# A change to a kernel

A Trainium2 kernel in raw Bass. Each change is traced through the code before it is run; then its result is given, and at the end why.

## The inputs

From the reference program:

~~~python
D_MODEL = 1024
BATCH = 1
SEQ = 512
DEPTH = 2
CHUNK = 64
N_MIXERS = 2
EPS = 1e-6
MLA_HEADS = 8
QK_NOPE = 128
QK_ROPE = 64
V_HEAD = 128
Q_LORA = 384
KV_LORA = 256
ROPE_THETA = 10000.0
Q_BLOCK = 128
SSM_WIDTH = D_MODEL
SSM_GROUP = 16
SSM_GROUPS = SSM_WIDTH // SSM_GROUP
SSM_STATE = 64
DT_MIN = 1e-3
DT_MAX = 1e-1
D_FF = 2816
CONV_W = 3
N_MLA_LAYERS = (DEPTH + 1) // 2
N_SSM_LAYERS = DEPTH // 2
kernel_name = "hybrid_mla_s5_convffn_stream_encoder"
~~~

The reference program's inputs, by name, type and shape:

~~~text
x: float32 [1, 512, 1024]
positions: int32 [1, 512]
mla_w_a: float32 [1, 1024, 704]
mla_g_q: float32 [1, 384]
mla_g_kv: float32 [1, 256]
mla_w_uq: float32 [1, 384, 1536]
mla_w_ukv: float32 [1, 256, 2048]
mla_w_o: float32 [1, 1024, 1024]
ssm_w_in: float32 [1, 1024, 1024]
ssm_lambda_re: float32 [1, 64, 64]
ssm_lambda_im: float32 [1, 64, 64]
ssm_log_dt: float32 [1, 64]
ssm_b_re: float32 [1, 64, 64, 16]
ssm_b_im: float32 [1, 64, 64, 16]
ssm_c_re: float32 [1, 64, 16, 64]
ssm_c_im: float32 [1, 64, 16, 64]
ssm_d: float32 [1, 1024]
ssm_w_glu: float32 [1, 1024, 2048]
ffn_w_up: float32 [2, 1024, 5632]
ffn_conv_w: float32 [2, 3, 5632]
ffn_conv_b: float32 [2, 5632]
ffn_w_down: float32 [2, 2816, 1024]
g_mix: float32 [2, 1024]
g_ffn: float32 [2, 1024]
g_final: float32 [1024]
~~~

## The kernel

This version passes the check below. Parts that the changes do not touch are left out, as marked.

~~~python
from contextlib import ExitStack
import numpy as np
import concourse.bass as bass
from concourse import mybir
P = 128
D, S, DEPTH = 1024, 512, 2
KD = D // P
TT = S // P
EPS = 1e-6
CHUNK = 64
HEADS, NOPE, ROPE, VH = 8, 128, 64, 128
Q_LORA, KV_LORA = 384, 256
# ... lines 13 to 20 left out
LQ = S // 64
NK = S // LQ
NJ = KD
# ... lines 24 to 26 left out
RH = 3
# ... lines 28 to 38 left out
FR = mybir.dt.float32r
# ... lines 40 to 48 left out
FIRST = {}
# ... lines 50 to 52 left out
    FIRST[_n] = _b
    _b += _c
    PHASE_OF += [_n] * _c
NBLOCKS = _b
# ... lines 57 to 76 left out
UNIT_END.update({FIRST["uq"] + _c: 2 * HEADS + 2 * _c + 2 for _c in range(6)})
def _bank(b):
    n = PHASE_OF[b]
    i = b - FIRST[n]
    if n == "wa":
        return (0, 1, 6, 7, 4, 5)[i]
# ... lines 83 to 89 stand in the diff
        return (4, 7)[i]
    if b < FIRST["win"]:
        return (0, 1, 7)[(b - FIRST["wo"] - 2) % 3]
    return (7, 0, 1)[(b - FIRST["up10"]) % 3]
BANK = [_bank(b) for b in range(NBLOCKS)]
def bank_free(b):
    return max([WA_READ.get(c, nth(c)) for c in range(b) if BANK[c] == BANK[b]], default=0)
TILE0, SQ0 = {}, {}
_b = 0
for _n, _c in [("x", 8), ("c", 5), ("o", 8), ("n_wo", 8), ("h00", 8), ("h01", 8), ("h02", 6), ("n_dn02", 8),
               ("y", 8), ("n_glu", 8), ("h10", 8), ("h11", 8), ("h12", 6)]:
    TILE0[_n] = _b
    _b += _c
_b = 0
for _n, _c in [("x", 8), ("c", 5), ("n_wo", 8), ("n_dn02", 8), ("n_glu", 8), ("n_dn12", 8)]:
    SQ0[_n] = _b
    _b += _c
NORMS = ["x", "kv", "q", "n_wo", "n_dn02", "n_glu", "n_dn12"]
SQ_END = {"x": 8, "kv": 8 + KKV, "q": 13, "n_wo": 21, "n_dn02": 29, "n_glu": 37, "n_dn12": 45}
WIDTH = {"q": Q_LORA, "kv": KV_LORA}
FFN0 = range(FIRST["wo"], FIRST["win"])
# ... lines 111 to 115 left out
for _b in FFN0:
# ... lines 117 to 121 left out
    for _o in OPS_AT[_b]:
        if _o % MAT_OPS == MAT_OPS // 2 - 1:
            SPILL_AT[_b + 5] = ("O", _o // MAT_OPS)
        if _o % MAT_OPS == MAT_OPS - 1:
            _n = max(_b + 3, FIRST["up00"])
            while _n - FIRST[PHASE_OF[_n]] < 2:
                _n += 1
            MAT_AT[_n] = _o // MAT_OPS
# ... lines 130 to 136 stand in the diff
assert len(TURN_AT) == 2 * len(TURN_PIECES) and all(any(_o % 3 == 0 for _o in OPS_AT[_b]) for _b in TURN_AT)
def build(nc, d):
    ctx = ExitStack()
    with ctx:
        base = [(nc.sbuf_base + 63) // 64 * 64]
# ... lines 142 to 149 left out
        def sem(name):
            return ctx.enter_context(nc.semaphore(name))
        X = keep("X", [P, KD, S])
        g_at = base[0]
        GH = keep("GH", [P, KD, S], FR)
        GL = keep("GL", [P, KD, S], FR)
        ah_at = base[0]
        AH = keep("AH", [P, KD, S], FR)
        al_at = base[0]
        AL = keep("AL", [P, KD, S], FR)
        RAW = [keep(f"RAW{i}", [P, 8 * P]) for i in range(RW)]
        WH = [keep(f"WH{i}", [P, 8 * P], FR) for i in range(RH)]
        WL = [keep(f"WL{i}", [P, 8 * P], FR) for i in range(RH)]
# ... lines 163 to 171 left out
        STD = keep("STD", [P, TT])
# ... lines 173 to 205 left out
        FB, _ = place("FB", [P, S], F32, q_at + 2048 * 5)
        SSKV, _ = place("SSKV", [P, S], F32, q_at + 2048 * 4)
# ... lines 208 to 217 left out
        WARM, _ = place("WARM", [P, S], F32, at)
# ... lines 219 to 246 left out
        BRE, _ = place("BRE", [P, NQ, C], F32, gm_at)
        BIM, _ = place("BIM", [P, NQ, C], F32, gm_at + 2048)
        KP, at = place("KP", [P, C, 2 * LQ - 1], F32, at)
        KT, at = place("KT", [P, LQ, C * LQ], F32, at)
        U2, XR, XI, UB, Y2, YB, RT = ([None, None] for _ in range(7))
        U2 = [None] * 3
        TM, O2 = [None] * NJ, [None] * NJ
# ... lines 254 to 274 left out
        VAL, _ = place("VAL", [P, S], F32, A0)
        SIG, _ = place("SIG", [P, S], F32, A0 + 2048)
        bank = [ctx.enter_context(nc.psum_tensor(f"bank{i}", [P, S], F32)) for i in range(8)]
        OD = nc.dram_tensor("od_scratch", (NJ, P, 2, QJ * C * LQ), F32, kind="Internal").ap()
        KD_ = nc.dram_tensor("kd_scratch", (NJ, P, LQ, C * LQ), F32, kind="Internal").ap()
        UD = nc.dram_tensor("ud_scratch", (NJ, P, LQ, NK), F32, kind="Internal").ap()
        TD = nc.dram_tensor("td_scratch", (3, P, P), F32, kind="Internal").ap()
        YD = nc.dram_tensor("yd_scratch", (NJ, P, LQ, NK), F32, kind="Internal").ap()
        s_raw = [sem(f"raw{i}_loaded") for i in range(RW)]
        s_hi, s_lo, s_mm, s_ev = sem("w_hi"), sem("w_lo"), sem("block_done"), sem("bank_read")
        s_rawh, s_hih, s_loh = [sem("raw0_half"), sem("raw1_half")], sem("w_hi_half"), sem("w_lo_half")
        s_thi, s_act = sem("tile_hi"), sem("tile_lo")
        s_sq, s_ss = sem("squared"), sem("sq_summed")
        s_st, s_std, s_dg, s_bc, s_rstd = sem("stat"), sem("std"), sem("diag"), sem("bcast"), sem("rstd")
        s_x = [sem(f"x{k}_loaded") for k in range(KD)]
        s_par, s_tab, s_pos, s_const = sem("gain_loaded"), sem("tables_loaded"), sem("pos_loaded"), sem("const_made")
        s_sml, s_ang, s_trig = sem("lambda_loaded"), sem("angles"), sem("trig")
        s_ra, s_cs, s_tdw, s_tdr = sem("rotary_angles"), sem("rotary_trig"), sem("trig_written"), sem("trig_spread")
        s_tv, s_fb, s_un, s_uh = sem("latent_squares"), sem("factor_copied"), sem("unit_done"), sem("unit_hi")
        s_read = {"kq": sem("kq_read"), "v": sem("v_read"), "r": sem("rope_read")}
        s_rq, s_rh, s_qr = sem("rope_turned"), sem("rope_hi"), sem("rope_halves")
        s_den, s_b, s_bb, s_neg = sem("ssm_den"), sem("B_loaded"), sem("B_made"), sem("C_negated")
        s_swp = [sem("even_halves_swapped"), sem("odd_halves_swapped")]
        s_sc, s_mx, s_p, s_pn, s_pt, s_ptc, s_pv = (sem(n) for n in (
            "scores", "row_max", "exps", "probs", "probs_t", "probs_t_copied", "pv"))
        s_c, s_cv, s_sg, s_h = (sem(n) for n in ("tap2", "conv", "gate", "hidden"))
        s_spar, s_pw, s_wk, s_wcs = sem("s5_loaded"), sem("powers"), sem("turn_powers"), sem("turns")
        s_O, s_G, s_bbk, s_et, s_etc = sem("O"), sem("G"), sem("BBK"), sem("ET"), sem("ET_copied")
        s_kp, s_k0, s_kt, s_kw, s_ow = sem("KP"), sem("K0"), sem("KT"), sem("kd_written"), sem("od_written")
# ... lines 304 to 322 stand in the diff
                for j in LAST3 for h in range(2)}
        HALF_W = (slice(0, 4 * P), slice(4 * P, 8 * P))
        block = ctx.enter_context(nc.Block())
        def gain(kind, k):
            g0 = {"mix0": 0, "mix1": KD, "ffn0": 2 * KD, "ffn1": 3 * KD, "final": 4 * KD,
                  "q": 5 * KD, "kv": 5 * KD + KQ}[kind]
            return GAIN[:, g0 + k:g0 + k + 1]
        def span(name):
            return range(FIRST[name], FIRST[name] + BLOCKS[name])
        def cmaj(dram):
            return bass.AP(dram.tensor, dram.offset, [[NK, P], [C * LQ * NK, GJ], [1, NK]])
        @block.sync
        def _(sp):
            def load(b):
                if b >= NBLOCKS:
                    return
                name = PHASE_OF[b]
                if b >= RW:
                    sp.wait_ge(s_lo, b - RW + 1)
                n = UNITS[name] * P
                sp.dma_start(RAW[b % RW][:, :n], d["w_" + name][b - FIRST[name]]).then_inc(s_raw[b % RW], 16)
            def load_half(b, h):
                sp.dma_start(RAW[b][:, HALF_W[h]], d["w_wa"][b][:, HALF_W[h]]).then_inc((s_rawh if h == 0 else s_raw)[b], 16)
            def x_in(k):
                sp.dma_start(X[:, k, :], d["x"][k]).then_inc(s_x[k], 16)
# ... lines 348 to 385 left out
            def swap(k):
                if k == 0:
                    sp.wait_ge(s_ev, WA_READ[5])
# ... lines 389 to 397 left out
            for b in range(4, FIRST["win"] + 4):
                load(b)
# ... lines 400 to 413 left out
            def u_out(j):
                sp.wait_ge(s_ev, nth(FIRST["win"] + j))
                sp.dma_start(UD[j], UB[j % 2][:]).then_inc(s_uw, 16)
            def u_in(j):
                if j >= 3:
# ... lines 419 to 431 stand in the diff
                sp.wait_ge(s_kw, 16 * (j + 1))
                if j in PLACE_FREE:
                    sp.wait_ge(s_Y, PLACE_FREE[j])
                sp.dma_start(TM[j][:], bass.AP(k.tensor, k.offset, [[C * LQ, P], [C * LQ * P, GJ], [1, C * LQ]])
                             ).then_inc(s_tmr[j], 16)
            sp.wait_ge(s_act, TILE0["h02"] + THIRDS[2][1])
            for j in (0, 1, 6):
                lags_in(j)
# ... lines 440 to 462 stand in the diff
                    sp.wait_ge(s_fin, len(PARTS) * h + i + 1)
                    sp.dma_start(d["out"][k:e, :, HALF[h]].rearrange("k p s -> p k s"), X[:, k:e, HALF[h]]
                                 ).then_inc(s_out, 16)
            sp.wait_ge(s_out, 16 * 2 * len(PARTS))
        @block.scalar
        def _(act):
            act_ = nc.scalar.activation
            def hi(b):
                if b >= NBLOCKS:
# ... lines 472 to 478 stand in the diff
                elif b >= RH:
                    act.wait_ge(s_mm, nth(b - RH))
                act_(w_hi(b)[:, :n], RAW[b % RW][:, :n], ACT.Copy).then_inc(s_hi, 1)
            def std(norm):
                act.wait_ge(s_st, NORMS.index(norm) + 1)
                if norm in ("kv", "q"):
                    act.wait_ge(s_tv, NORMS.index(norm))
                act_(STD[:], MSQ[:] if norm in ("kv", "q") else bank[2][:, 0:TT], ACT.Sqrt, bias=EPST[:, 0:1],
                     scale=1.0 / WIDTH.get(norm, D)).then_inc(s_std, 1)
# ... lines 488 to 490 left out
            def x_hi(k):
                act.wait_ge(s_x[k], 16)
                act_(GH[:, k, :], X[:, k, :], ACT.Identity, scale=gain("mix0", k)).then_inc(s_thi, 1)
            def x_square(k):
                if k >= 2:
                    act.wait_ge(s_ss, k - 1)
                square(X[:, k, :], SQ[k % 2], "x", k)
            def latent_square(b, j, used):
                act.wait_ge(s_mm, nth(b))
                act.wait_ge(s_ss, used)
                square(bank[BANK[b]][:], SQ[j], "c", b)
            def latent_hi(b, j):
                act.wait_ge(s_ev, WA_READ[b])
                act_(AH[:, b, :], CT[j][:], ACT.Copy).then_inc(s_thi, 1)
            def factor(norm, dst):
                act.wait_ge(s_bc, NORMS.index(norm) + 1)
                act_(dst[:], bank[3][:], ACT.Copy).then_inc(s_fb, 1)
            def hi_half(b, h):
                act.wait_ge((s_rawh if h == 0 else s_raw)[b], 16)
                act_(WH[b][:, HALF_W[h]], RAW[b][:, HALF_W[h]], ACT.Copy).then_inc(s_hih if h == 0 else s_hi, 1)
# ... lines 511 to 553 left out
            act_(NSIN[:], TRIG[1][:], ACT.Copy, scale=-1.0).then_inc(s_cs, 1)
# ... lines 555 to 557 left out
            def unit_hi(u):
# ... lines 559 to 561 left out
                if kind == "k":
                    act_(KH[:, i, :], src, ACT.Copy).then_inc(s_uh, 1)
                elif kind == "n":
                    act_(QH[:, i, :], src, ACT.Copy).then_inc(s_uh, 1)
                elif kind == "v":
                    b, t = i // TT, i % TT
                    act_(V[:, t, 512 * b:512 * b + 512], src, ACT.Copy).then_inc(s_read["v"], 1)
                else:
                    if i >= 2:
                        act.wait_ge(s_qr, i - 1)
                    act_(RAWR[(i + 1) % 3][:], src, ACT.Copy).then_inc(s_read["r"], 1)
            def key_rope_hi():
                act.wait_ge(s_rq, 1)
                act_(KR1[:], RAWR[0][:], ACT.Copy).then_inc(s_rh, 1)
            def rope_hi(r, parts=(0, 1)):
# ... lines 577 to 580 left out
                if 1 in parts:
                    act_(QRS[64:128, 2 * r + 1, :], t[64:128, :], ACT.Copy).then_inc(s_rh, 1)
# ... lines 583 to 666 left out
            def next_tile(key, kind, j, b):
                act.wait_ge(s_ev, nth(b))
                if kind != "final":
                    act_(GH[:, j, :], X[:, j, :], ACT.Identity, scale=gain(kind, j)).then_inc(s_thi, 1)
                square(X[:, j, :], SQ[j % 2], key, j)
                if kind == "final":
                    act_(X[:, j, :], X[:, j, :], ACT.Identity, scale=gain(kind, j)).then_inc(s_xg, 1)
            for j, b in enumerate(span("wo")):
                act.wait_ge(s_mm, nth(b))
# ... lines 676 to 679 left out
            def block_rows(j):
                if j >= 1:
                    act.wait_ge(s_et, j)
                for r, t in enumerate((BBR, BBI)):
                    for gi in range(2):
                        rows = slice(64 * gi, 64 * gi + 64)
                        m = act_(BBK[rows, r, :, C * gi:C * gi + C], t[rows, QJ * j:QJ * j + QJ, :], ACT.Copy)
                m.then_inc(s_bbk, 1)
            def matrices_out(j):
# ... lines 689 to 693 left out
                act_(KP[:, :, LQ:], bank[6][:, 0:P].rearrange("p (c s) -> p c s", s=LQ)[:, :, 0:LQ - 1],
                     ACT.Copy).then_inc(s_etc, 1)
            def lags_out(j):
# ... lines 697 to 702 left out
                act_(KT[:].rearrange("p t (c s) -> p t c s", s=LQ), lags, ACT.Copy).then_inc(s_kt, 1)
# ... lines 704 to 710 left out
            def ffn(l, done):
# ... lines 712 to 716 left out
                for t, (f0_, n) in enumerate(THIRDS):
# ... lines 718 to 721 left out
                    def hid(i):
                        act.wait_ge(s_h, h0 + i + 1)
                        act_(AH[:, i, :], HH[:], ACT.Copy).then_inc(s_thi, 1)
                    for i in range(n):
                        for p in range(2):
                            b = FIRST[f"up{l}{t}"] + 2 * i + p
                            c = 2 * h0 + 2 * i + p
                            act.wait_ge(s_mm, nth(b))
# ... lines 730 to 732 left out
                            act.wait_ge(s_ev, nth(b))
# ... lines 734 to 742 left out
                    for j, b in enumerate(span(f"dn{l}{t}")):
# ... lines 744 to 746 left out
                        act.wait_ge(s_mm, nth(b))
# ... lines 748 to 754 left out
            def final_squares(h):
                for i, j in enumerate(LAST3):
# ... lines 757 to 761 left out
                    act_(SQ[j % 2][:, HALF[h]], X[:, j, HALF[h]], ACT.Square).then_inc(s_sqh, 1)
                    if j < KD - 1:
                        act_(X[:, j, HALF[h]], X[:, j, HALF[h]], ACT.Identity, scale=gain("final", j)).then_inc(s_xg, 1)
            def final_std(h):
                act.wait_ge(s_mh, h + 1)
                act_(STD[:, 2 * h:2 * h + 2], bank[2 + 2 * h][:, 0:2], ACT.Sqrt, bias=EPST[:, 0:1],
                     scale=1.0 / D).then_inc(s_sdh, 1)
            ffn(0, ("n_wo", "n_dn02", "mix1"))
            std("n_dn02")
            def decay(j):
                if j >= 2:
                    act.wait_ge(s_X, j - 1)
                else:
                    act.wait_ge(s_k0, NJ + 1 + 1)
                act_(RT[j % 2][:, :, 1:], small["r8"][:, QJ * j:QJ * j + QJ].unsqueeze(2).broadcast_to(
                    [P, QJ, NK - 1]), ACT.Copy).then_inc(s_rt, 1)
# ... lines 778 to 811 stand in the diff
                act_(SIG[:], bank[BANK[b]][:], ACT.Sigmoid).then_inc(s_sig, 1)
                next_tile("n_glu", "ffn1", i, b)
            ffn(1, ("n_glu", "n_dn12", "final"))
            act_(STD[:], STD[:], ACT.Sqrt)
            for h in range(2):
# ... lines 817 to 820 left out
            nc.scalar.dma_start(d["out"][k:e, :, HALF[1]].rearrange("k p s -> p k s"), X[:, k:e, HALF[1]]).then_inc(s_out, 16)
        @block.vector
        def _(dve):
            v = nc.vector
            def lo(b):
                if b >= NBLOCKS:
                    return
                n = UNITS[PHASE_OF[b]] * P
                dve.wait_ge(s_hi, b + 1)
                v.tensor_tensor(w_lo(b)[:, :n], RAW[b % RW][:, :n], w_hi(b)[:, :n].bitcast(F32),
                                ALU.subtract).then_inc(s_lo, 1)
            def add_square(key, j, ss=None, first=False):
# ... lines 833 to 837 left out
                else:
                    dve.wait_ge(s_ss, n)
                    v.tensor_tensor(ss[:], ss[:], SQ[j % 2][:], ALU.add).then_inc(s_ss, 1)
            def rstd_cols(norm, col):
                dve.wait_ge(s_std, NORMS.index(norm) + 1)
# ... lines 843 to 851 left out
            def rstd_copy(norm, dst):
                dve.wait_ge(s_bc, NORMS.index(norm) + 1)
                v.tensor_copy(dst[:], bank[3][:]).then_inc(s_rstd, 1)
                v.drain()
            def rstd(norm, dst, col):
                dve.wait_ge(s_std, NORMS.index(norm) + 1)
                v.reciprocal(col[:], STD[:]).then_inc(s_dg, 1)
# ... lines 859 to 878 left out
            def x_lo(k):
                dve.wait_ge(s_thi, k + 1)
                v.scalar_tensor_tensor(out=GL[:, k, :], in0=X[:, k, :], scalar=gain("mix0", k),
                                       in1=GH[:, k, :].bitcast(F32), op0=ALU.mult, op1=ALU.subtract).then_inc(s_act, 1)
            def lo_half(b, h):
                dve.wait_ge(s_hih if h == 0 else s_hi, b + 1)
                v.tensor_tensor(WL[b][:, HALF_W[h]], RAW[b][:, HALF_W[h]], WH[b][:, HALF_W[h]].bitcast(F32),
                                ALU.subtract).then_inc(s_loh if h == 0 else s_lo, 1)
# ... lines 887 to 903 left out
            def latent(b, j, factor):
                g = gain("kv", b) if b < KKV else gain("q", b - KKV)
                dve.wait_ge(s_fb, factor)
                if b >= KKV:
                    dve.wait_ge(s_act, TILE0["c"] + b - 1)
                v.scalar_tensor_tensor(out=CT[j][:], in0=bank[BANK[b]][:], scalar=g, in1=FB[:],
                                       op0=ALU.mult, op1=ALU.mult).then_inc(s_ev, 1)
            def latent_lo(b, j):
                dve.wait_ge(s_thi, TILE0["c"] + b + 1)
                v.tensor_tensor(AL[:, b, :], CT[j][:], AH[:, b, :].bitcast(F32), ALU.subtract).then_inc(s_act, 1)
            def mean_square(norm):
                c0 = TT * NORMS.index(norm)
                dve.wait_ge(s_st, NORMS.index(norm) + 1)
# ... lines 917 to 920 left out
            v.tensor_tensor(SSKV[:], SQ[0][:], SQ[1][:], ALU.add).then_inc(s_ss, 2)
# ... lines 922 to 950 left out
            def unit_lo(u):
                kind, i = unit_kind(u)
                hi_, lo_ = (KH, KL) if kind == "k" else (QH, QL)
# ... lines 954 to 971 left out
            def rope_lo(r, parts=(0, 1)):
                t = RAWR[(r + 1) % 3]
                dve.wait_ge(s_rh, r + 2)
                for i in parts:
                    rows, other = (slice(0, 64), slice(64, 128)) if i == 0 else (slice(64, 128), slice(0, 64))
# ... lines 977 to 1143 left out
            def turn_op(i):
                c, o = divmod(i, 2)
                n, q0, nq = TURN_PIECES[c]
                sl, ks = slice(q0, q0 + nq), slice(1, n)
# ... lines 1148 to 1174 left out
            for j, b in enumerate(span("wo")):
                dve.wait_ge(s_mm, nth(b))
# ... lines 1177 to 1182 left out
            def ffn(l, done):
                rstd(done[0], RSTD, RCOL)
                for t, (f0_, n) in enumerate(THIRDS):
# ... lines 1186 to 1190 left out
                    def hidden_lo(i):
                        dve.wait_ge(s_thi, hk + i + 1)
                        v.tensor_tensor(AL[:, i, :], HH[:], AH[:, i, :].bitcast(F32), ALU.subtract).then_inc(s_act, 1)
                    for i in range(n):
                        for p in range(2):
                            b = FIRST[f"up{l}{t}"] + 2 * i + p
                            c = 2 * h0 + 2 * i + p
                            dve.wait_ge(s_mm, nth(b))
                            v.tensor_tensor(Z[p][:, 2:S + 2], bank[BANK[b]][:], RSTD[:], ALU.mult).then_inc(s_ev, 1)
# ... lines 1200 to 1221 left out
                    for j, b in enumerate(span(f"dn{l}{t}")):
# ... lines 1223 to 1225 left out
                        dve.wait_ge(s_mm, nth(b))
# ... lines 1227 to 1234 left out
            def final_add(j, h):
                dve.wait_ge(s_lh, 3 * h + j - (KD - 3) + 1)
                v.tensor_tensor(X[:, j, HALF[h]], bank[LAST[j, h]][:, HALF[h]], X[:, j, HALF[h]], ALU.add).then_inc(s_xh, 1)
            def final_sum(j, h):
# ... lines 1239 to 1242 left out
                v.tensor_tensor(SS[:, HALF[h]], SS[:, HALF[h]], SQ[j % 2][:, HALF[h]], ALU.add).then_inc(s_ssh, 1)
            def final_factor(h):
                dve.wait_ge(s_sdh, h + 1)
                v.reciprocal(RCOL[:, 2 * h:2 * h + 2], STD[:, 2 * h:2 * h + 2]).then_inc(s_rch, 1)
# ... lines 1247 to 1265 left out
            def u_out(j):
                b = FIRST["win"] + j
                dve.wait_ge(s_mm, nth(b))
                if j >= 2:
                    dve.wait_ge(s_uw, 16 * (j - 1))
                v.tensor_tensor(UB[j % 2][:], bank[BANK[b]][:].rearrange("p (k s) -> p s k", s=LQ),
                                RSTD[:].rearrange("p (k s) -> p s k", s=LQ), ALU.mult).then_inc(s_ev, 1)
            def states(j):
                p = j % 2
                n = QJ * NK
                sh = [P, 2, n]
                wc, ws = (t[:, QJ * j:QJ * j + QJ, :].rearrange("p q k -> p (q k)").unsqueeze(1).broadcast_to(sh)
                          for t in (WC, WS))
                rt = RT[p][:].rearrange("p q k -> p (q k)")
                e = bank[2 + p][:].rearrange("p (r n) -> p r n", r=2)
                q = "p (q k) -> p q k"
                if j == 0:
                    dve.wait_ge(s_wcs, 1)
                dve.wait_ge(s_E, j + 1)
                v.drain()
                v.tensor_tensor(SA[:], e, wc, ALU.mult)
                v.tensor_tensor(SB[:], e, ws, ALU.mult)
                v.drain()
                v.tensor_tensor(SE[:, 0], SA[:, 0], SB[:, 1], ALU.add)
                v.tensor_tensor(SE[:, 1], SA[:, 1], SB[:, 0], ALU.subtract)
                v.drain()
                dve.wait_ge(s_rt, j + 1)
                for r in range(2):
                    v.tensor_tensor_scan(SA[:, r], rt, SE[:, r], 0.0, ALU.mult, ALU.add)
                v.drain()
                v.tensor_tensor(SE[:], SA[:], wc, ALU.mult)
                v.tensor_tensor(SB[:], SA[:], ws, ALU.mult)
                v.drain()
                if j >= 2:
                    dve.wait_ge(s_Y, j - 1)
                v.tensor_tensor(XR[p][:, :, 1:], SE[:, 0].rearrange(q, k=NK), SB[:, 1].rearrange(q, k=NK), ALU.subtract)
                v.tensor_tensor(XI[p][:, :, 1:], SB[:, 0].rearrange(q, k=NK), SE[:, 1].rearrange(q, k=NK),
# ... lines 1303 to 1339 stand in the diff
            v.drain()
            ffn(1, ("n_glu", "n_dn12", "final"))
            final_add(KD - 3, 0)
            final_sum(KD - 3, 0)
            final_add(KD - 2, 0)
# ... lines 1345 to 1359 left out
        def _(pool):
# ... lines 1361 to 1403 left out
            tt(f["t3"], f["t1"], f["t2"], ALU.add).then_inc(s_ang, 1)
# ... lines 1405 to 1437 left out
            for k in range(LQ):
# ... lines 1439 to 1448 left out
            while 2 * n < NK:
# ... lines 1450 to 1453 left out
            def fetch(j):
                g.dma_start(O2[j][:], OD[j].rearrange("p r (q n) -> p r q n", q=QJ)).then_inc(s_or[j], 16)
            pool.wait_ge(s_ow, 16 * NJ)
            pool.wait_ge(s_et, NJ)
            pool.wait_ge(s_act, TILE0["h02"] + THIRDS[2][1])
            for j in (0, 1, 6):
# ... lines 1460 to 1466 stand in the diff
                fetch(j)
        @block.tensor
        def _(pe):
            mm = nc.tensor.matmul
            def unit(b, u, hi_, lo_, k, start, stop, out=None):
                out = bank[BANK[b]][:] if out is None else out
                wh, wl = w_hi(b)[:, u * P:(u + 1) * P], w_lo(b)[:, u * P:(u + 1) * P]
                mm(out, wh, hi_[:, k, :], start=start, stop=False)
                mm(out, wh, lo_[:, k, :], start=False, stop=False)
                return mm(out, wl, hi_[:, k, :], start=False, stop=stop)
            def ready(b):
                pe.wait_ge(s_lo, b + 1)
                if bank_free(b) > 0:
                    pe.wait_ge(s_ev, bank_free(b))
            def stats(norm, ss=None):
                ss = ss or SS
                c0 = {"kv": TT, "q": 2 * TT}.get(norm, 0)
                pe.wait_ge(s_ss, SQ_END[norm])
                for t in range(TT):
                    for r0 in range(0, P, 32):
                        m = mm(bank[2][r0:r0 + 32, c0 + t:c0 + t + 1], ss[:, t * P + r0:t * P + r0 + 32], ONES[:, 0:1],
                               start=True, stop=True)
                m.then_inc(s_st, 1)
            def spread_column(out, t):
                return mm(out[:, t * P:(t + 1) * P], RCOL[:, t:t + 1].broadcast_to([P, P]), IDENT[:], start=True, stop=True)
            def bcast(norm):
                pe.wait_ge(s_dg, NORMS.index(norm) + 1)
                if norm.startswith("n_"):
                    for t in range(TT):
                        m = spread_column(bank[3], t)
# ... lines 1497 to 1503 stand in the diff
                    pe.wait_ge(s_act, tile0 + HEADS - 1)
                for k in range(n - 1):
                    if name != "wo":
                        pe.wait_ge(s_act, tile0 + k + 1)
                    unit(B, k, hi_, lo_, k, k == 0, False)
                def second(k):
                    if k == 0:
                        ready(B + 1)
                    return unit(B + 1, k, hi_, lo_, k, k == 0, k == n - 1)
                for k in range(ahead):
                    second(k)
                pe.wait_ge(s_act, tile0 + n)
                unit(B, n - 1, hi_, lo_, n - 1, False, True).then_inc(s_mm, 1)
                if norm:
# ... lines 1518 to 1524 stand in the diff
                    ready(B + 2)
# ... lines 1526 to 1531 stand in the diff
                ready(b)
                for k in range(n):
                    m = unit(b, k, hi_, lo_, k, k == 0, k == n - 1)
                m.then_inc(s_mm, 1)
            pe.wait_ge(s_const, 1)
            for _ in range(4):
                mm(bank[3][:], ONES[:], WARM[:], start=True, stop=True)
            def some(b, ks):
                if 0 in ks and b < 2:
                    pe.wait_ge(s_loh, b + 1)
                elif 0 in ks or (4 in ks and b < 2):
                    ready(b)
                for k in ks:
                    if b == 0:
                        pe.wait_ge(s_act, TILE0["x"] + k + 1)
                    m = unit(b, k, GH, GL, k, k == 0, k == KD - 1)
                if KD - 1 in ks:
                    m.then_inc(s_mm, 1)
# ... lines 1550 to 1569 left out
            def unit_free(u):
# ... lines 1571 to 1574 left out
                elif UNIT_BANK[u] == 4:
                    pe.wait_ge(s_ev, WA_READ[4])
                else:
                    pe.wait_ge(s_ev, WA_READ[{0: 0, 1: 1, 5: 5}[UNIT_BANK[u]]])
            def project(u):
# ... lines 1580 to 1582 left out
                if kind == "k":
                    b = FIRST["ukv"] + 2 * (i // 4)
                    pe.wait_ge(s_lo, b + 1)
                    if u == 0:
                        pe.wait_ge(s_act, TILE0["c"] + KKV)
# ... lines 1588 to 1598 left out
                else:
# ... lines 1600 to 1602 left out
                    if c == 0:
                        pe.wait_ge(s_act, TILE0["c"] + KKV + KQ)
# ... lines 1605 to 1618 left out
            def scores(n):
# ... lines 1620 to 1636 left out
                mm(out, QRS[:, h, qs], KR2[h % 2][:, :N], start=False, stop=True).then_inc(s_sc, 1)
# ... lines 1638 to 1648 left out
            def pv(h, kbs):
                if 0 in kbs:
# ... lines 1651 to 1656 left out
                    if h >= 2:
                        pe.wait_ge(s_act, TILE0["o"] + h - 1)
# ... lines 1659 to 1663 left out
            pe.wait_ge(s_ev, 6)
# ... lines 1665 to 1673 left out
            def heads(i, ks):
                for h in ks:
                    pe.wait_ge(s_act, TILE0["o"] + h + 1)
                    m = unit(WO + i, h, AH, AL, h, h == 0, h == KD - 1)
                if KD - 1 in ks:
                    m.then_inc(s_mm, 1)
# ... lines 1680 to 1746 left out
            def final_sums(h):
# ... lines 1748 to 1750 left out
                for t, rows, cols in tiles:
                    mm(bank[2 + 2 * h][rows, t:t + 1], SS[:, cols], ONES[:, 0:1], start=(t == 0), stop=False,
                       skip_group_check=True)
                pe.wait_ge(s_sqh, 3 * h + 3)
                for t, rows, cols in tiles:
                    m = mm(bank[2 + 2 * h][rows, t:t + 1], SQ[1][:, cols], ONES[:, 0:1], start=False, stop=True,
                           skip_group_check=True)
# ... lines 1758 to 1763 left out
            ffn(0, "n_wo", TILE0["n_wo"])
            def inputs(j):
                pe.wait_ge(s_ur[j % 3], 16 * (j // 3 + 1))
                if j == 0:
                    pe.wait_ge(s_etc, NJ)
                if j >= 2:
                    pe.wait_ge(s_X, j - 1)
                for q in range(QJ):
                    for r in range(2):
                        for gi in range(2):
                            rows = slice(64 * gi, 64 * gi + 64)
                            c0 = (QJ * r + q) * NK
                            m = mm(bank[2 + j % 2][rows, c0:c0 + NK], ET[:, j, r, q, rows], U2[j % 3][:, 2 * q + gi, :],
                                   start=True, stop=True)
                m.then_inc(s_E, 1)
            def outputs_of_inputs(j):
                p = j % 2
                pe.wait_ge(s_tmr[j], 16)
                if j == 1:
                    pe.wait_ge(s_ev, nth(FIRST["win"] + 2))
                if j >= 2:
# ... lines 1785 to 1840 stand in the diff
                last_half(j, 0, range(6))
            last_half(KD - 3, 1, range(4))
            final_sums(0)
            last_half(KD - 3, 1, range(4, 6))
            last_half(KD - 2, 1, range(2))
            final_spread(0)
# ... lines 1847 to 1850 left out
def kernel(**inp):
# ... lines 1852 to 1857 left out
    def blocks(w, n=P):
# ... lines 1859 to 1886 left out
    glu = a["ssm_w_glu"][0].reshape(D, 2, KD, P).transpose(0, 2, 1, 3).reshape(D, 2 * D)
# ... lines 1888 to 1910 left out
~~~

## The check

Each version is built for the chip and then run in the instruction-level simulator with its race detector on. The run must end, and the outputs must be finite and agree with the reference within bounds. A version can fail by a data race, a semaphore race, a deadlock, NaN or inf, wrong values, a read of memory that it has not written, or a refusal by the build. The simulator fills memory that was never written with NaN and refuses most reads of bytes that still belong to an earlier tile.

## Change 1, to the kernel above

~~~diff
--- before.py
+++ after.py
@@ -83,7 +83,7 @@
     if n == "win":
         return 7 if i == 2 else (0, 1)[(i + (i > 2)) % 2]
     if n == "glu":
-        return (1, 0, 2)[i % 3]
+        return (1, 0, 2, 4, 5, 6)[i % 6]
     if n in ("uq", "ukv"):
         return None
     if n == "wo" and i < 2:
@@ -130,7 +130,7 @@
             SPILL_AT[_n + 6] = ("K", _o // MAT_OPS)
 SWAP_AT = {FIRST["uq"] + 1: 0, FIRST["uq"] + 4: 1, FIRST["uq"] + 5: 2, FIRST["wo"]: 3, FIRST["wo"] + 1: 4}
 PLACE_FREE = {3: 1, 5: 2, 7: 4}
-LAGS_AT = {2: 4, 3: 3, 4: 5, 6: 7}
+LAGS_AT = {3: 3, 4: 5, 6: 7}
 assert _i == MAT_OPS * NJ and len(MAT_AT) == NJ and len(SPILL_AT) == 2 * NJ
 TURN_PIECES = [(2, 0, NQ), (4, 0, NQ), (8, 0, NQ), (16, 0, NQ), (32, 0, NQ // 2), (32, NQ // 2, NQ // 2)]
 TURN_AT = {_b: _n for _n, _b in enumerate([FIRST[_p] + _c for _p in ("dn00", "dn01") for _c in range(1, 7)])}
@@ -304,19 +304,23 @@
         s_tmr, s_or = [sem(f"TM{j}_loaded") for j in range(NJ)], [sem(f"O{j}_loaded") for j in range(NJ)]
         s_uw, s_ur = sem("ud_written"), [sem(f"U{i}_loaded") for i in range(3)]
         s_rt, s_E, s_X, s_Y, s_g = sem("RT"), sem("E"), sem("states"), sem("Y"), sem("gelu")
-        s_yw, s_yr = sem("yd_written"), [sem("YB0_loaded"), sem("YB1_loaded")]
+        s_yw, s_yr = [sem("even_yd_written"), sem("odd_yd_written")], [sem("YB0_loaded"), sem("YB1_loaded")]
         s_sig = sem("sigmoid")
         s_fin, s_out = sem("final"), sem("out_written")
         s_lh, s_xh, s_sqh, s_ssh, s_mh, s_sdh, s_rch, s_bch, s_xg = (sem(n) for n in (
             "last_block_half", "last_x_half", "last_square_half", "sums_half", "stat_half", "final_std_half", "factor_half",
             "factor_spread_half", "x_weighted"))
         HALF = (slice(0, S // 2), slice(S // 2, S))
-        SPARE = FIRST["glu"] + 3
-        SPARE_H, SPARE_L = (t[:, KD - 2:KD, :].rearrange("p a s -> p (a s)") for t in (GH, GL))
+        SPARE = {FIRST["glu"] + 3: KD - 2, FIRST["glu"] + 4: KD - 4}
         def w_hi(b):
-            return SPARE_H if b == SPARE else WH[b % RH][:]
+            if b in SPARE:
+                return GH[:, SPARE[b]:SPARE[b] + 2, :].rearrange("p a s -> p (a s)")
+            return WH[b % RH][:]
         def w_lo(b):
-            return SPARE_L if b == SPARE else WL[b % RH][:]
+            if b in SPARE:
+                return GL[:, SPARE[b]:SPARE[b] + 2, :].rearrange("p a s -> p (a s)")
+            return WL[b % RH][:]
+        COLUMN_TILES = (slice(0, 64), slice(64, 128))
         PARTS = ((0, 3), (3, 5), (5, 7), (7, 8))
         LAST3 = range(KD - 3, KD)
         LAST = {(j, h): (BANK[NBLOCKS - KD + j] if h == 0 else 6 if j == KD - 3 else BANK[NBLOCKS - KD + j - 1])
@@ -419,13 +423,10 @@
                     sp.wait_ge(s_Y, j - 2)
                 sp.wait_ge(s_uw, 16 * (j + 1))
                 sp.dma_start(U2[j % 3][:], cmaj(UD[j])).then_inc(s_ur[j % 3], 16)
-            def y_out(j):
-                sp.wait_ge(s_g, j + 1)
-                sp.dma_start(cmaj(YD[j]), Y2[j % 2][:]).then_inc(s_yw, 16)
             def y_in(j):
                 if j >= 2:
                     sp.wait_ge(s_act, TILE0["y"] + j - 1)
-                sp.wait_ge(s_yw, 16 * (j + 1))
+                sp.wait_ge(s_yw[j % 2], 16 * (j // 2 + 1))
                 sp.dma_start(YB[j % 2][:], YD[j]).then_inc(s_yr[j % 2], 16)
             def lags_in(j):
                 k = KD_[j]
@@ -440,23 +441,20 @@
             load(FIRST["win"] + 4)
             sp.wait_ge(s_mm, nth(FIRST["win"] - 1))
             lags_in(2)
+            lags_in(4)
             for t in range(NJ):
-                u_out(t)
                 if t >= 4:
                     y_in(t - 4)
+                u_out(t)
                 u_in(t)
-                if t >= 3:
-                    y_out(t - 3)
                 load(FIRST["win"] + 5 + t)
                 if t in LAGS_AT:
                     lags_in(LAGS_AT[t])
-            y_in(NJ - 4)
-            y_out(NJ - 3)
-            y_in(NJ - 3)
-            for j in (NJ - 2, NJ - 1):
-                y_out(j)
+            for j in range(NJ - 4, NJ - 1):
                 y_in(j)
-            for b in range(FIRST["win"] + 5 + NJ, NBLOCKS):
+            load(FIRST["win"] + 5 + NJ)
+            y_in(NJ - 1)
+            for b in range(FIRST["win"] + 6 + NJ, NBLOCKS):
                 load(b)
             for h in range(2):
                 for i, (k, e) in enumerate(PARTS[:-1] if h == 1 else PARTS):
@@ -472,7 +470,7 @@
                     return
                 n = UNITS[PHASE_OF[b]] * P
                 act.wait_ge(s_raw[b % RW], 16 * (b // RW + 1))
-                if b == SPARE:
+                if b in SPARE:
                     act.wait_ge(s_mm, nth(FIRST["win"] + NJ - 1))
                 elif b >= RH and PHASE_OF[b - RH] in ("ukv", "uq"):
                     act.wait_ge(s_un, UNIT_END[b - RH])
@@ -778,34 +776,40 @@
             def gelu(j):
                 act.wait_ge(s_Y, j + 1)
                 if j >= 2:
-                    act.wait_ge(s_yw, 16 * (j - 1))
+                    act.wait_ge(s_yw[j % 2], 16 * (j // 2))
                 for gi in range(2):
                     m = act_(Y2[j % 2][:, gi::2, :], bank[4 + 2 * (j % 2) + gi][:, 0:QJ * NK].rearrange(
                         "p (a k) -> p a k", k=NK), ACT.Gelu_apprx_tanh)
                 m.then_inc(s_g, 1)
+            def y_out(j):
+                act.wait_ge(s_g, j + 1)
+                nc.scalar.dma_start(cmaj(YD[j]), Y2[j % 2][:]).then_inc(s_yw[j % 2], 16)
             def y_tile(j):
                 act.wait_ge(s_yr[j % 2], 16 * (j // 2 + 1))
-                act_(AH[:, j, :].rearrange("p (k s) -> p s k", s=LQ), YB[j % 2][:], ACT.Copy).then_inc(s_thi, 1)
+                act_(AH[:, j, :], YB[j % 2][:].rearrange("p s k -> p (s k)"), ACT.Copy).then_inc(s_thi, 1)
             decay(0)
             decay(1)
-            for t in range(NJ + 4):
+            for t in range(NJ + 3):
+                if t >= 3:
+                    gelu(t - 3)
+                    y_out(t - 3)
+                if t == NJ + 2:
+                    act_(STD[:], STD[:], ACT.Sigmoid)
                 if t < NJ:
                     act.wait_ge(s_mm, nth(FIRST["win"] + t))
                     hi(FIRST["win"] + t + RH)
-                if 3 <= t < NJ + 3:
-                    gelu(t - 3)
-                if 3 <= t < NJ + 1:
-                    decay(t - 1)
-                if t == NJ + 3:
-                    hi(SPARE)
                 if t >= 4:
                     y_tile(t - 4)
-            act_(STD[:], STD[:], ACT.Sigmoid)
+                if NJ <= t < NJ + len(SPARE):
+                    hi(FIRST["win"] + t + RH)
+                if 2 <= t < NJ:
+                    decay(t)
+            y_tile(NJ - 1)
             for i in range(KD):
                 b = FIRST["glu"] + 2 * i + 1
                 for p in range(2):
                     act.wait_ge(s_mm, nth(b - 1 + p))
-                    if b - 1 + p + RH != SPARE:
+                    if b - 1 + p + RH not in SPARE:
                         hi(b - 1 + p + RH)
                 if i > 0:
                     act.wait_ge(s_ev, nth(b - 2))
@@ -1303,37 +1307,39 @@
                                 ALU.add).then_inc(s_X, 1)
             def y_lo(j):
                 dve.wait_ge(s_thi, TILE0["y"] + j + 1)
-                t = "p (k s) -> p s k"
-                v.tensor_tensor(AL[:, j, :].rearrange(t, s=LQ), YB[j % 2][:],
-                                AH[:, j, :].bitcast(F32).rearrange(t, s=LQ), ALU.subtract).then_inc(s_act, 1)
-            for t in range(NJ + 4):
-                if t < NJ:
-                    u_out(t)
-                if t == 2:
-                    states(0)
-                if t < NJ:
-                    lo(FIRST["win"] + t + RH)
-                if 3 <= t < NJ + 2:
+                v.tensor_tensor(AL[:, j, :], YB[j % 2][:].rearrange("p s k -> p (s k)"),
+                                AH[:, j, :].bitcast(F32), ALU.subtract).then_inc(s_act, 1)
+            for t in range(NJ):
+                if t >= 2:
                     states(t - 2)
-                if t == NJ + 1:
-                    y_lo(t - 5)
-                if t == NJ + 3:
-                    lo(SPARE)
-                if t >= 4 and t != NJ:
+                u_out(t)
+                lo(FIRST["win"] + t + RH)
+                if 4 <= t < NJ - 1:
                     y_lo(t - 4)
+            states(NJ - 2)
+            y_lo(NJ - 5)
+            states(NJ - 1)
+            y_lo(NJ - 4)
+            lo(FIRST["glu"] + 3)
+            y_lo(NJ - 3)
+            lo(FIRST["glu"] + 4)
+            y_lo(NJ - 2)
+            y_lo(NJ - 1)
             for i in range(KD):
                 b = FIRST["glu"] + 2 * i
                 dve.wait_ge(s_mm, nth(b))
                 v.tensor_copy(VAL[:], bank[BANK[b]][:]).then_inc(s_ev, 1)
-                if b + RH != SPARE:
+                if b + RH not in SPARE:
                     lo(b + RH)
                 dve.wait_ge(s_mm, nth(b + 1))
                 dve.wait_ge(s_sig, i + 1)
                 v.drain()
                 v.tensor_tensor(VAL[:], VAL[:], SIG[:], ALU.mult)
                 v.drain()
-                v.tensor_tensor(X[:, i, :], VAL[:], X[:, i, :], ALU.add).then_inc(s_ev, 1)
-                lo(b + 1 + RH)
+                x = X[:, i, :].rearrange("p (k s) -> p s k", s=LQ)
+                v.tensor_tensor(x, VAL[:].rearrange("p (s k) -> p s k", s=LQ), x, ALU.add).then_inc(s_ev, 1)
+                if b + 1 + RH not in SPARE:
+                    lo(b + 1 + RH)
                 next_tile("n_glu", "ffn1", i, first=(i == 0))
             for p in range(2):
                 v.memset(Z[p][:, 0:2], 0.0)
@@ -1460,7 +1466,6 @@
                 fetch(j)
             pool.wait_ge(s_mm, nth(FIRST["win"] - 1))
             fetch(2)
-            pool.wait_ge(s_ur[2], 16)
             fetch(4)
             for j in (3, 5, 7):
                 pool.wait_ge(s_Y, PLACE_FREE[j])
@@ -1497,7 +1502,7 @@
                     m.then_inc(s_bc, 1)
                     return
                 mm(bank[3][:], ONES[:], DIAG[:].rearrange("p a b -> p (a b)"), start=True, stop=True).then_inc(s_bc, 1)
-            def first_pair(name, tile0, n, hi_, lo_, norm=None, ahead=0):
+            def first_pair(name, tile0, n, hi_, lo_, norm=None, ahead=0, inside=None):
                 B = FIRST[name]
                 ready(B)
                 if name == "wo":
@@ -1518,7 +1523,7 @@
                     stats(norm)
                 for k in range(ahead, n):
                     m = second(k)
-                    if name == "win" and k == ahead + 2:
+                    if name == "win" and k == ahead:
                         bcast(norm)
                 m.then_inc(s_mm, 1)
                 if norm:
@@ -1526,6 +1531,8 @@
                     for k in range(n):
                         if name != "win" and k == 2:
                             bcast(norm)
+                        if inside and k == 6:
+                            inside()
                         m = unit(B + 2, k, hi_, lo_, k, k == 0, k == n - 1)
                     m.then_inc(s_mm, 1)
             def whole(b, n, hi_, lo_):
@@ -1785,56 +1792,63 @@
                     pe.wait_ge(s_g, j - 1)
                 for gi in range(2):
                     for q in range(QJ):
-                        mm(bank[4 + 2 * p + gi][:, q * NK:(q + 1) * NK], TM[j][:, 2 * q + gi, :], U2[j % 3][:, 2 * q + gi, :],
-                           start=(q == 0), stop=False, skip_group_check=True)
+                        for rows in COLUMN_TILES:
+                            mm(bank[4 + 2 * p + gi][rows, q * NK:(q + 1) * NK], TM[j][:, 2 * q + gi, rows],
+                               U2[j % 3][:, 2 * q + gi, :], start=(q == 0), stop=False, skip_group_check=True)
             def outputs_of_states(j):
                 p = j % 2
                 pe.wait_ge(s_X, j + 1)
                 pe.wait_ge(s_or[j], 16)
                 for r, x in enumerate((XR, XI)):
                     for q in range(QJ):
-                        for gi in range(2):
-                            rows = slice(64 * gi, 64 * gi + 64)
-                            m = mm(bank[4 + 2 * p + gi][:, q * NK:(q + 1) * NK], O2[j][rows, r, q, :], x[p][rows, q, 0:NK],
-                                   start=False, stop=(r == 1), skip_group_check=True)
+                        for out in COLUMN_TILES:
+                            for gi in range(2):
+                                rows = slice(64 * gi, 64 * gi + 64)
+                                m = mm(bank[4 + 2 * p + gi][out, q * NK:(q + 1) * NK], O2[j][rows, r, q, out],
+                                       x[p][rows, q, 0:NK], start=False, stop=(r == 1), skip_group_check=True)
                 m.then_inc(s_Y, 1)
             def outputs(j):
                 outputs_of_inputs(j)
                 outputs_of_states(j)
             def glu_part(blocks, ks):
-                for i in blocks:
-                    b = FIRST["glu"] + i
-                    for k in ks:
+                for k in ks:
+                    for i in blocks:
+                        b = FIRST["glu"] + i
                         if k == 0:
                             ready(b)
                             if BANK[b] == 2:
                                 pe.wait_ge(s_X, NJ - 1)
+                            if BANK[b] == 4:
+                                pe.wait_ge(s_g, NJ - 1)
                         pe.wait_ge(s_act, TILE0["y"] + k + 1)
                         m = unit(b, k, AH, AL, k, k == 0, k == KD - 1)
-                    if KD - 1 in ks:
-                        m.then_inc(s_mm, 1)
-            first_pair("win", TILE0["n_dn02"], KD, GH, GL, norm="n_dn02", ahead=3)
-            for t in range(2, NJ):
-                if t > 2:
-                    whole(FIRST["win"] + t, KD, GH, GL)
-                inputs(t - 2)
-                if t >= 3:
-                    outputs(t - 3)
+                        if k == KD - 1:
+                            m.then_inc(s_mm, 1)
+            first_pair("win", TILE0["n_dn02"], KD, GH, GL, norm="n_dn02", ahead=3, inside=lambda: inputs(0))
+            for t in range(3, NJ):
+                b = FIRST["win"] + t
+                ready(b)
+                for k in range(KD):
+                    if k == 4:
+                        inputs(t - 2)
+                        outputs(t - 3)
+                    m = unit(b, k, GH, GL, k, k == 0, k == KD - 1)
+                m.then_inc(s_mm, 1)
+            glu_part((0,), range(3))
             inputs(NJ - 2)
-            glu_part((0,), (0, 1))
             outputs(NJ - 3)
+            glu_part((1,), range(3))
             inputs(NJ - 1)
-            glu_part((0,), (2,))
-            glu_part((1,), (0,))
             outputs(NJ - 2)
-            outputs_of_inputs(NJ - 1)
-            glu_part((1,), (1, 2))
-            outputs_of_states(NJ - 1)
-            glu_part((0, 1), (3,))
-            glu_part((2,), range(4))
-            for k in range(4, KD):
-                glu_part((0, 1, 2), (k,))
-            for b in span("glu")[3:]:
+            glu_part((2,), range(3))
+            glu_part((0, 1, 2), (3,))
+            outputs(NJ - 1)
+            glu_part((0, 1, 2), (4,))
+            glu_part((3,), range(5))
+            for k in range(5, KD):
+                glu_part(range(4), (k,))
+            pe.wait_ge(s_g, NJ)
+            for b in span("glu")[4:]:
                 whole(b, KD, AH, AL)
             ffn(1, "n_glu", TILE0["n_glu"])
             for j in LAST3:
~~~

### Trace

**1. Hunks in order.**
- `_bank`: glu rotates over banks 1,0,2,4,5,6.
- `LAGS_AT` drops t=2, so TM[4] loads earlier.
- `s_yw` becomes two semaphores. `SPARE` becomes two blocks: glu+3 in GH/GL tiles 6,7 and glu+4 in tiles 4,5. `COLUMN_TILES` is new.
- SP: `y_out` leaves, `y_in` waits on parity, and the loop is reordered.
- ACT: `y_out` arrives, `y_tile` is contiguous, and the loop is reordered.
- DVE: `y_lo` is contiguous, the loop is reordered, and the X add uses a permuted view.
- Pool: the wait `s_ur[2]` goes.
- PE: `inside`, earlier `bcast`, matmuls split by output rows, and new interleaving.

**2. Permutation.** YB is [P, LQ, NK], as the old view `"p (k s) -> p s k"` shows. AH column c is now s·64+k, and AL matches. The GLU mixes only channels, so VAL and SIG carry the same column order. The add views X as token k·8+s in [s,k] and VAL as (s k) in [s,k], so element (s,k) meets token 8k+s on both sides. `next_tile` then sees X in token order. Values agree.

**3. s_yw.** `y_out(j)` raises `s_yw[j%2]` to 16(j//2+1). For j=2, `gelu(2)` waits 16 on the even semaphore, so DMA 0 has landed before Y2[0] is rewritten and DMA 2 is issued. For j=7, `gelu(7)` waits 48 on the odd one. Each semaphore has one DMA in flight. `y_in(6)` waits 64, which only DMA 6 can complete. The DMA is issued after `act.wait_ge(s_g, j + 1)`, so it does not rely on queue order behind the gelu. The same question for s_uw: `u_in(t)` still waits 16(t+1) before SP issues another UD write, so that count is unambiguous too.

**4. Start of win.** PE finishes win+0 and win+1, then runs six units of win+2 (bank 7) before `inputs(0)`. That waits `s_ur[0]`≥16, which needs DVE `u_out(0)` (s_mm of win+0, RSTD) and SP's two DMAs. RSTD needs `bcast`, now at k=3 of win+1. It waits s_dg, supplied by ACT and DVE after s_st, with no later PE work needed. Can `inputs(0)` overwrite bank 2 while std reads it? s_ur[0] follows DVE's s_std wait, so no. Bank 3 for `inputs(1)` follows DVE `u_out(1)`, which uses the RSTD copied out of bank 3.

**5. Middle trips.** PE t=3: win+3 k=4 runs inputs(1), then outputs(0), needing s_X≥1. DVE t=2 runs states(0) on s_E=1 before u_out(2), and decay(0) is already done. DVE t=3 runs states(1) on s_E=2, then u_out(3) after s_mm.
- ACT t=3: gelu(0), y_out(0), hi(win+6), decay(3) on s_X≥2.
- t=4: SP y_in(0) needs y_out(0), and precedes u_out(4). ACT runs gelu(1), hi(win+7), y_tile(0), decay(4) on s_X≥3. DVE runs states(2) on s_E=3, u_out(4), lo(win+7), y_lo(0).
- t=6: y_in(2) needs s_act y+1 (y_lo(0), DVE t=4) and y_out(2) (ACT t=5).
- t=7: SP y_in(3) needs y_lo(1) and y_out(3); u_in(7) needs s_Y≥5, from outputs(4) in PE t=7.

No cycle appears.

**6. Epilogue.** glu+0 k=0..2 needs y_lo(2) (DVE t=6) and bank 1 released by u_out(6). inputs(6) needs U2[0] third load (SP t=6). outputs(5) needs s_g≥4 and states(5). glu+1 needs u_out(7). inputs(7) needs u_in(7). outputs(6) needs s_g≥5 (gelu(4), ACT t=7) and states(6), which DVE runs before y_lo(3). glu+2 in bank 2 waits s_X≥7, so states(6) has read it. k=3 needs y_lo(3). outputs(7) needs s_g≥6 (gelu(5), ACT t=8) and states(7). states(7) itself needs s_Y≥6, already given, and decay(7) from ACT t=7. k=4 needs y_lo(4), whose y_in(4) waits y_lo(2). glu+3 needs lo(glu+3), placed after y_lo(4). y_lo(7) needs gelu(7), thus outputs(7), already issued. SP's load(glu+5) precedes y_in(7). RW is not shown, but even a small ring waits on a lo that precedes y_lo(6). It closes.

**7. Weight order.** ACT hi runs win+3..glu+2 for t=0..7, glu+3 at t=8, glu+4 at t=9, then i=0 skips both and i=1 starts glu+5. DVE follows the same sequence, with glu+3 and glu+4 skipped at i=0. The s_hi and s_lo ordinals hold. The spare views are 2·512 = 1024 columns, matching n. Is GH tile 4 still read by win? `act.wait_ge(s_mm, nth(FIRST["win"] + NJ - 1))` closes that, and lo follows s_hi. GH[4] is rewritten by next_tile at i=4 after s_ev of glu+9, past glu+4's matmuls.

**8. Banks.** gelu even uses 4,5 and gelu odd uses 6,7. glu+3 in bank 4 waits s_g≥7, so gelu(6) is done, and outputs(7) uses 6,7. Bank 5 is first used by glu+4 and bank 6 by glu+5, after `pe.wait_ge(s_g, NJ)`. Later reuse goes through s_ev: even blocks are read by VAL's copy, odd ones by SIG, with DVE's s_ev after s_sig. Bank 2 for stats of n_glu: glu+14 is read by DVE before the last s_ss.

**9. Column tiles.** The Trainium skill's PSUM page says first_mm clears a bank over the written quadrants only. q=0 rows 0:64 clears quadrants 0,1 and q=0 rows 64:128 clears 2,3. Later q find clear bits and overwrite, and the states matmuls add. Does q≥1 lose q=0 sums? No start follows in those quadrants. Different row tiles (gi) go to different banks, so that page's row-tile collision does not arise. Operands are 64 columns starting at 0 or 64, legal positions. Interleaved win and glu groups sit in other banks: 0,1 (7 for win+2, closed before outputs(1) and guarded by s_ev), then 2 and 4.

**10. Early TM[4], O2[4].** Both used to follow win+2; both now wait only for dn02's matmuls (`nth(FIRST["win"] - 1)`), plus s_kw≥80 for TM[4]. Their addresses are in lines left out. `PLACE_FREE` names only 3, 5 and 7 as shared places, and 2 already loads at this same point. No printed line gives 4 an old reader between dn02 and win+2; this stays unproved. Consumption in outputs(4) waits s_tmr[4] and s_or[4].

**11. Buffers.** YB[j%2] is reloaded after y_lo(j-2). U2 reload waits s_Y j-2. XR[p] waits s_Y j-1. VAL at i=0 follows s_mm of glu+0, which follows outputs(7) and all y_lo. The earlier Sigmoid on STD comes after DVE's reciprocal, by way of s_Y and s_X.

**12. Weighing.** Waits, banks and permutation all close. The riskiest new access is glu+3 into bank 4, closed by `pe.wait_ge(s_g, NJ - 1)`. The remaining doubt is the unseen place of TM[4]/O2[4]. The forecast is that the version passes.

Verdict before the run: it passes the check (chance of passing: 79 in 100).

### Result

The version passed the check. It also gave the right result on a Trainium2 chip.

## Why change 1 passed

A near version failed with a semaphore race:

~~~text
SemaphoreRace: Activation (I-1883) increments semaphore 204:yd_written from 16 to 32 and is not ordered after SP (I-531)'s wait for it >= 16, which can be met by Activation (I-1872) (incremented it to 16) and also by this update: on hardware the wait may pass after either.
~~~

From that version to this one:

~~~diff
--- before.py
+++ after.py
@@ -305,5 +305,5 @@
         s_uw, s_ur = sem("ud_written"), [sem(f"U{i}_loaded") for i in range(3)]
         s_rt, s_E, s_X, s_Y, s_g = sem("RT"), sem("E"), sem("states"), sem("Y"), sem("gelu")
-        s_yw, s_yr = sem("yd_written"), [sem("YB0_loaded"), sem("YB1_loaded")]
+        s_yw, s_yr = [sem("even_yd_written"), sem("odd_yd_written")], [sem("YB0_loaded"), sem("YB1_loaded")]
         s_sig = sem("sigmoid")
         s_fin, s_out = sem("final"), sem("out_written")
@@ -427,5 +427,5 @@
                 if j >= 2:
                     sp.wait_ge(s_act, TILE0["y"] + j - 1)
-                sp.wait_ge(s_yw, 16 * (j + 1))
+                sp.wait_ge(s_yw[j % 2], 16 * (j // 2 + 1))
                 sp.dma_start(YB[j % 2][:], YD[j]).then_inc(s_yr[j % 2], 16)
             def lags_in(j):
@@ -777,5 +777,5 @@
                 act.wait_ge(s_Y, j + 1)
                 if j >= 2:
-                    act.wait_ge(s_yw, 16 * (j - 1))
+                    act.wait_ge(s_yw[j % 2], 16 * (j // 2))
                 for gi in range(2):
                     m = act_(Y2[j % 2][:, gi::2, :], bank[4 + 2 * (j % 2) + gi][:, 0:QJ * NK].rearrange(
@@ -784,5 +784,5 @@
             def y_out(j):
                 act.wait_ge(s_g, j + 1)
-                nc.scalar.dma_start(cmaj(YD[j]), Y2[j % 2][:]).then_inc(s_yw, 16)
+                nc.scalar.dma_start(cmaj(YD[j]), Y2[j % 2][:]).then_inc(s_yw[j % 2], 16)
             def y_tile(j):
                 act.wait_ge(s_yr[j % 2], 16 * (j // 2 + 1))
~~~

The easiest place to break was the new path for YD. `y_out` now runs on ACT, while `y_in` waits on SP. ACT trip 4 issues `y_out(1)` before `y_tile(0)`, so nothing forces SP past `y_in(0)`'s wait before that increment.

With one `s_yw`, DMA 1's increment from 16 to 32 could also meet SP's wait for 16. The message names this pattern, and its counts give the pair: the increment to 16 is `y_out(0)` and the one from 16 to 32 is `y_out(1)`. The rule is that an increment which can also meet a wait must be ordered after the wait or after the increments that the wait counted. DMA 1's was ordered after neither, since `gelu(1)` has no wait on `s_yw`. The Trainium skill's DMA page adds that two DMAs in flight on one semaphore can pass a wait with the earlier data still missing.

`.then_inc(s_yw[j % 2], 16)` removes DMA 1 from the even count. The next even increment is DMA 2, in ACT trip 5. It follows `y_tile(0)` in trip 4, whose wait on `s_yr[0]` needs `y_in(0)`'s DMA, which SP issues only after its own wait. In general `y_tile(j-2)` precedes `y_out(j)`. On the producer side, `act.wait_ge(s_yw[j % 2], 16 * (j // 2))` keeps one DMA in flight per semaphore and protects Y2.

The trace in hindsight. The forecast was right. Step 3 was the deciding one, and it holds: it showed one DMA in flight per semaphore through `gelu`'s wait, which orders each increment after the same-parity increments that SP's earlier wait counts. `y_tile(j-2)` before `y_out(j)` also orders it after that wait, which is not needed as well.

Step 10 is false in "both now wait only for dn02's matmuls": O2[4] also stands behind Pool's waits for `s_ow` at 128, `s_et` at 8 and `s_act`, and TM[4] behind SP's own earlier wait on `s_act`. Its doubt about the places of TM[4] and O2[4] rested on left-out lines; the pass settles it for the checker, and the chip run gave the right result. In step 3, 64 for `y_in(6)` and 48 for `gelu(7)` hold, and so does `s_g` at 7 for bank 4 in step 8.

To carry over. When a DMA moves to another queue than the waiter of its semaphore, check for each wait that the next increment of that same semaphore is ordered after the wait has passed or after the increments that the wait counts, as well as that the buffer is free.
